# A change to a kernel

A Trainium2 kernel in Tile. Each change is traced through the code before it is run; then its result is given, and at the end why.

## The inputs

From the reference program:

~~~python
D_MODEL = 2048
BATCH = 1
SEQ = 512
DEPTH = 1
DEC_BATCH = 8
DEC_SEQ = 8
PAST_LEN = 512
PAGE_SIZE = 128
RET_HEADS = 4
RET_DK = 256
RET_DV = 256
RET_WIDTH = RET_HEADS * RET_DV
RET_CHUNK = 128
NSA_HEADS = 16
NSA_KV = 4
NSA_REP = NSA_HEADS // NSA_KV
HEAD_DIM = 64
NSA_WIDTH = NSA_HEADS * HEAD_DIM
CMP_LEN = 32
CMP_STRIDE = 16
CMP_HIDDEN = 256
SEL_BLK = 64
SEL_TOPK = 16
WINDOW = 512
WIN_QBLK = 128
SEL_QBLK = 32
SCALE = HEAD_DIM ** -0.5
D_MIX = RET_WIDTH + NSA_WIDTH
SPLITS = (RET_HEADS * RET_DK, RET_HEADS * RET_DK, RET_WIDTH, RET_WIDTH, NSA_WIDTH, 6 * NSA_KV * HEAD_DIM, 3 * NSA_HEADS)
D_IN = sum(SPLITS)
D_FF = 5632
CONV_W = 3
EPS = 1e-6
kernel_name = 'retnet_nsa_hymba_convffn_step'
_drawn_inputs = setup_inputs
def setup_inputs(seed: int = 0) -> dict:
    key = jax.random.key(seed)
    ks = iter(jax.random.split(key, 32))
    def nrm(shape, scale):
        return jax.random.normal(next(ks), shape, jnp.float32) * scale
    n_pages = PAST_LEN // PAGE_SIZE
    n_used = DEC_BATCH * n_pages
    n_pool = n_used + max(1, n_used // 4)
    win_buf = min(WINDOW, PAST_LEN)
    L = DEPTH
    return {
        'x_prompt': nrm((BATCH, SEQ, D_MODEL), 1.0),
        'x_sample': nrm((DEC_BATCH, DEC_SEQ, D_MODEL), 1.0),
        'cache_kv': nrm((L, n_pool, PAGE_SIZE, 4, NSA_KV, HEAD_DIM), 1.0),
        'cache_win': nrm((L, DEC_BATCH, win_buf, 2, NSA_KV, HEAD_DIM), 1.0),
        'state_ret': nrm((L, DEC_BATCH, RET_HEADS, RET_DK, RET_DV), 0.5),
        'state_conv': nrm((L, DEC_BATCH, CONV_W - 1, 2 * D_FF), 1.0),
        'page_table': jax.random.permutation(next(ks), n_pool)[:n_used].reshape(DEC_BATCH, n_pages).astype(jnp.int32),
        'g_attn': 1.0 + nrm((L, D_MODEL), 0.1),
        'w_in': nrm((L, D_MODEL, D_IN), D_MODEL ** -0.5),
        'q_norm': 1.0 + nrm((L, HEAD_DIM), 0.1),
        'k_norm_cmp': 1.0 + nrm((L, HEAD_DIM), 0.1),
        'k_norm_slc': 1.0 + nrm((L, HEAD_DIM), 0.1),
        'k_norm_win': 1.0 + nrm((L, HEAD_DIM), 0.1),
        'cmp_pe': nrm((L, 2, CMP_LEN, HEAD_DIM), 0.5),
        'cmp_w1': nrm((L, 2, CMP_LEN, HEAD_DIM, CMP_HIDDEN), (CMP_LEN * HEAD_DIM) ** -0.5),
        'cmp_b1': nrm((L, 2, CMP_HIDDEN), 0.01),
        'cmp_w2': nrm((L, 2, CMP_HIDDEN, HEAD_DIM), CMP_HIDDEN ** -0.5),
        'cmp_b2': nrm((L, 2, HEAD_DIM), 0.01),
        'ret_gn': 1.0 + nrm((L, RET_HEADS, RET_DV), 0.1),
        'w_out': nrm((L, D_MIX, D_MODEL), D_MIX ** -0.5),
        'g_ffn': 1.0 + nrm((L, D_MODEL), 0.1),
        'w_up': nrm((L, D_MODEL, 2 * D_FF), D_MODEL ** -0.5),
        'conv_w': nrm((L, CONV_W, 2 * D_FF), CONV_W ** -0.5),
        'conv_b': nrm((L, 2 * D_FF), 0.01),
        'w_down': nrm((L, D_FF, D_MODEL), D_FF ** -0.5),
    }
def setup_inputs(seed=0):
    import zlib
    import numpy as np
    out = dict(_drawn_inputs(seed))
    spreads = {}
    factors = {'q_norm': 3.494, 'k_norm_cmp': 8.0, 'cmp_b1': 8.0, 'cmp_b2': 8.0, 'conv_b': 8.0}
    for name, (base, spread) in spreads.items():
        noise = np.random.default_rng([zlib.crc32(name.encode()), seed]).standard_normal(out[name].shape)
        drawn = base * np.exp(spread * noise) if base else spread * noise
        out[name] = __import__('jax').numpy.asarray(drawn.astype(out[name].dtype))
    for name, factor in factors.items():
        out[name] = (out[name] * factor).astype(out[name].dtype)
    return out
~~~

## The kernel

This version passes the check below. Parts that the changes do not touch are left out, as marked.

~~~python
from collections import deque
from contextlib import ExitStack
import numpy as np
import concourse.bass as bass
from concourse import mybir
from concourse.bass import ds
F32 = mybir.dt.float32
F32R = mybir.dt.float32r
I32 = mybir.dt.int32
AF = mybir.ActivationFunctionType
ALU = mybir.AluOpType
AX = mybir.AxisListType
PSUM = bass.MemoryType.PSUM
DRAM = bass.MemoryType.DRAM
NT = 576
NP = 512
HB = 288
D_FF = 5632
EPS = 1e-6
# ... lines 20 to 26 stand in the diff
class Stream:
    def __init__(self, k, raw_bufs, ahead):
        self.k = k
        self.raws = {}
        self.raw_order = []
        self.raw_tiles = {}
        self.chunks = []
        self.loaded = 0
        self.prepped = self.split = 0
        self.late = None
        self.used = 0
        self.raw_bufs = raw_bufs
        self.ahead = ahead
        self.parts = {}
        self.last_use = {}
    def add(self, key, ap, shape, sub):
        if key not in self.raws:
            self.raws[key] = (ap, shape)
            self.raw_order.append(key)
        self.chunks.append((key, sub))
        self.last_use[key] = len(self.chunks) - 1
        return len(self.chunks) - 1
    def load(self):
        key = self.raw_order[self.loaded]
        ap, shape = self.raws[key]
        t = self.k.wpool.tile([128] + list(shape), F32, name="raw", tag="raw", bufs=self.raw_bufs)
        self.k.nc.sync.dma_start(out=t, in_=ap)
        self.raw_tiles[key] = t
        self.loaded += 1
    def _prep(self):
        key, sub = self.chunks[self.prepped]
        if key not in self.raw_tiles:
            self._lo()
        while key not in self.raw_tiles:
            self.load()
        src = sub(self.raw_tiles[key])
        w = src.shape[-1]
# ... lines 64 to 76 left out
        done = sum(1 for q in self.raw_order[:self.loaded] if self.last_use[q] < self.split)
        while self.loaded < len(self.raw_order) and self.loaded - done < self.raw_bufs:
            self.load()
    def get(self, j):
        if j >= self.prepped:
            self.prep_to(j + 1)
        if j >= self.split:
            self._lo()
        return self.parts.pop(j)
# ... lines 86 to 88 left out
class Clock:
    def __init__(self):
        self.at = {"pe": 0.0, "dve": 0.0, "act": 0.0, "pool": 0.0, "sync": 0.0}
        self.written, self.read = {}, {}
        self.last = 0.0
        self.busy = []
    def issue(self, eng, outs, ins, cost, dma=0.0):
# ... lines 96 to 98 left out
        for x in ins:
            t = max(t, self.written.get(x, -1e9) + 180)
        for x in outs:
            t = max(t, self.read.get(x, -1e9) + 180)
# ... lines 103 to 106 left out
        for x in ins:
            self.read[x] = max(self.read.get(x, 0.0), end)
        for x in outs:
            self.written[x] = end
# ... lines 111 to 123 left out
    def ready(self, *tiles):
        return max([self.written.get(t.tensor.name, 0.0) for t in tiles], default=0.0)
class Engine:
    def __init__(self, eng, clock, name, cost):
        self._eng, self._clock, self._name, self._cost = eng, clock, name, cost
    def __getattr__(self, f):
# ... lines 130 to 133 left out
        def call(*a, **kw):
# ... lines 135 to 141 left out
            self._clock.issue(self._name, [x.tensor.name for x in outs], [x.tensor.name for x in ins], c,
                              4.0 * outs[0].shape[0] * _n(outs[0]) if dma else 0.0)
            return fn(*a, **kw)
        return call
def _n(ap):
    n = 1
    for d in ap.shape[1:]:
# ... lines 149 to 165 left out
class ActCost:
    def __init__(self):
        self.table = None
    def __call__(self, f, a, kw):
        fn = a[2] if len(a) > 2 else kw.get("func")
        c = 1.0 * _n(a[0]) + (110 if kw.get("accum_out") is not None else 10)
# ... lines 172 to 177 left out
class Nc:
    def __init__(self, nc, clock):
        self.tensor = Engine(nc.tensor, clock, "pe", pe_cost)
        self.vector = Engine(nc.vector, clock, "dve", dve_cost)
        self.scalar = Engine(nc.scalar, clock, "act", ActCost())
        self.gpsimd = Engine(nc.gpsimd, clock, "pool", pool_cost)
        self.sync = Engine(nc.sync, clock, "sync", None)
class Thread:
    def __init__(self, gen, time, last):
        self.gen, self.time, self.last, self.eng, self.done = gen, time, last, "pe", False
class Kern:
    def __init__(self, tc, a, dbg=None, stop=None):
        self.clock = Clock()
        self.tc, self.nc, self.a = tc, Nc(tc.nc, self.clock), a
# ... lines 192 to 195 left out
        self.free = {}
        self.slots = {}
        self.held = set()
    def spawn(self, gen, now=False, first=False):
        k = self.clock
        th = Thread(gen, k.last + 180, k.last)
        self.threads.insert(0, th) if first else self.threads.append(th)
# ... lines 203 to 206 left out
        while not all(t.done for t in ths):
            yield WAIT
    def step(self, th):
        k = self.clock
        while True:
# ... lines 212 to 222 left out
            if d is WAIT:
                th.time = now + 20
                return False
            if d is NOW:
# ... lines 227 to 241 left out
    def runs(self, th):
        k = self.clock.at
        return th.time <= max(k["pe"], k[th.eng])
    def pump(self):
        k = self.clock.at
        for _ in range(6):
            if max(k["dve"], k["act"]) - k["pe"] > self.backlog:
                return
            for th in list(self.threads):
# ... lines 251 to 255 left out
    def until(self, ok):
        idle = 0
        while not ok():
            th = min(self.threads, key=lambda t: t.time)
            self.clock.at["pe"] = max(self.clock.at["pe"], th.time)
# ... lines 261 to 279 left out
    def split_ps(self, hi, lo, src, p):
        self.held.add(p.tensor.name)
        return self.spawn(self._split(hi, lo, src, p), first=True)
    def split_sb(self, hi, lo, src):
        return self.spawn(self._split(hi, lo, src), first=True)
    def _split(self, hi, lo, src, p=None):
        yield "act", src
        self.act(hi, src)
        yield "dve", hi
        self.sub(lo, src, hi.bitcast(F32))
        if p is not None:
            self.done(p)
    def mm(self, out, l, r, start, stop, **kw):
        self.nc.tensor.matmul(out, l, r, start=start, stop=stop, **kw)
    def mm3(self, out, l, r, start, stop, **kw):
        self.mm(out, l[0], r[0], start, False, **kw)
        self.mm(out, l[1], r[0], False, False, **kw)
        self.mm(out, l[0], r[1], False, stop, **kw)
    def tr(self, out, in_):
        k = in_.shape[0]
# ... lines 300 to 321 stand in the diff
    def done(self, t):
# ... lines 323 to 329 stand in the diff
    def halves(ps):
        return ps.rearrange("p (a b) -> p a b", a=2)[:, :, :HB]
    @staticmethod
    def h2(t):
        return t.rearrange("p (a b) -> p a b", a=2)
    def dram(self, name, shape):
        return self.dpool.tile(list(shape), F32, name=name)
    def gemm(self, tiles, on_kt=None, before=None, ahead=None):
        outs = [self.zp() for _ in tiles]
        nq = len(tiles[0][0])
        for q in range(nq):
            parts = [self.st.get(t[0][q]) for t in tiles]
            for i in range(4):
                if before:
                    before(tiles[0][2][4 * q + i])
                for t, o, (hi, lo) in zip(tiles, outs, parts):
                    kt = t[2][4 * q + i]
                    ahi, alo = self.acts[kt] if t[3] is None else t[3][kt]
# ... lines 348 to 362 left out
    def add_tile(self, w, kts, c0, M, key):
        ids = []
        for h in range(len(kts) // 8):
            r = kts[8 * h] * 128
            ap = w[r:r + 1024, c0:c0 + M].rearrange("(k p) c -> p k c", p=128)
            for s in range(2):
                ids.append(self.st.add((key, c0, r), ap, (8, M), lambda t, s=s: t[:, 4 * s:4 * s + 4, :]))
        return ids
    def add_pair(self, w, kts, c0, c1, key):
        ids = ([], [])
        for h in range(len(kts) // 8):
            r = kts[8 * h] * 128
            for s in range(2):
                for n, c in enumerate((c0, c1)):
                    ap = w[r:r + 1024, c:c + 128].rearrange("(k p) c -> p k c", p=128)
                    ids[n].append(self.st.add((key, c, h), ap, (8, 128), lambda t, s=s: t[:, 4 * s:4 * s + 4, :]))
        return ids
    def consts(self, xp):
# ... lines 381 to 387 left out
        load = nc.gpsimd.dma_start
        load(out=rows[0:16], in_=v("g_ffn", 128))
        load(out=rows[16:24], in_=a["ret_gn"].rearrange("l h (r c) -> (l h r) c", c=128))
        load(out=rows[24:28], in_=a["cmp_b1"].rearrange("l c (r p) -> (l c r) p", p=128))
        for i, n in enumerate(("q_norm", "k_norm_slc", "k_norm_win", "k_norm_cmp")):
            for s in range(2):
                load(out=rows[28 + i:29 + i, 64 * s:64 * s + 64], in_=a[n])
        for s in range(2):
            load(out=rows[32:34, 64 * s:64 * s + 64], in_=a["cmp_b2"].rearrange("l c d -> (l c) d"))
        load(out=rows[34:66], in_=a["cmp_pe"].rearrange("l c (k t) d -> (l c k) (t d)", t=2))
        self.page = cp.tile([1, 32], I32, name="page")
        load(out=self.page, in_=a["page_table"].rearrange("b p -> (b p)").rearrange("(o n) -> o n", o=1))
        self.eps = cp.tile([128, 1], F32, name="eps")
        nc.vector.memset(self.eps, EPS)
        self.half = cp.tile([128, 2], F32, name="half")
        nc.vector.memset(self.half, 0.0)
        for h in range(2):
            nc.vector.memset(self.half[64 * h:64 * h + 64, h:h + 1], 1.0)
# ... lines 406 to 416 stand in the diff
        self.nc.vector.tensor_scalar(self.qg8, self.vec[:, 44:45], 0.125, None, op0=ALU.mult)
    def root(self, out, in_, n):
        self.act(out, in_, AF.Sqrt, scale=1.0 / n, bias=self.eps[:in_.shape[0]])
        self.nc.vector.reciprocal(out, out)
    def x_start(self, xp):
        nc, a = self.nc, self.a
        self.xs, self.xT, self.xblock = [], [], {}
        for b, (k, n) in enumerate(XB):
            c = slice(128 * k, 128 * (k + n))
            x = xp.tile([128, 4, 128 * n], F32, name=f"x{b}")
            d = xp.tile([64, 128 * n], F32, name=f"d{b}")
            nc.sync.dma_start(out=x, in_=a["x_prompt"][0, :, c].rearrange("(t p) c -> p t c", p=128))
            nc.sync.dma_start(out=d, in_=a["x_sample"].rearrange("b t d -> (b t) d")[:, c])
            self.xs.append((x, d))
            self.xblock.update((k + i, (b, i)) for i in range(n))
            if b == 0:
                self.st.load()
                self.st.load()
# ... lines 435 to 441 stand in the diff
        x, d = self.xs[b]
        p = self.ps("fa")
# ... lines 444 to 450 stand in the diff
        hi = self.apool.tile([128, NT], F32R, name=f"ah{kt}", tag=f"ah{kt}")
        lo = self.apool.tile([128, NT], F32R, name=f"al{kt}", tag=f"al{kt}")
        xt = self.z("xt")
        g = self.vec[:, kt:kt + 1]
        self.act(xt[:, :NP], p)
        self.act(xt[:, NP:], self.px[:, 64 * i:64 * i + 64])
        self.act(hi, xt, scale=g)
        nc.vector.scalar_tensor_tensor(lo, xt, g, hi.bitcast(F32), op0=ALU.mult, op1=ALU.subtract)
        self.acts[kt] = (hi, lo)
        dst = self.dram(f"xT{kt}", (128, NT))
        nc.gpsimd.dma_start(out=dst, in_=xt)
        self.xT.append(dst)
        for _ in range(2 if kt % 2 else 1):
            if self.sums:
                self.x_sum(*self.sums.pop(0))
    def x_sum(self, b, t):
        x, d = self.xs[b]
        src, o = (x[:, t], self.ss[:, t, b:b + 1]) if t < 4 else (d, self.ssd[:, b:b + 1])
        j = self.junk[t == 4][:src.shape[0], :src.shape[1]]
# ... lines 470 to 473 left out
    def x_norm(self):
        nc = self.nc
        r = self.cpool.tile([128, 5], F32, name="xr")
        nc.vector.tensor_reduce(out=r[:, 0:4], in_=self.ss, axis=AX.X, op=ALU.add)
        nc.vector.tensor_reduce(out=r[:64, 4:5], in_=self.ssd, axis=AX.X, op=ALU.add)
# ... lines 479 to 481 left out
    def x_rstd(self, r):
        nc = self.nc
        p, pd = self.ps("fa"), self.ps("fa")
# ... lines 485 to 489 left out
    def ev(self, ps, M=128, scale=None):
        z = self.z()
        r = self.h2(self.rstd[:M])
        if scale is None:
# ... lines 494 to 498 left out
    def gates_done(self, ps):
# ... lines 500 to 507 left out
        p = yield from self.want("fa", hold=True)
# ... lines 509 to 513 left out
    def norms(self, sq, w, sel, n, use):
        H = sel.shape[1]
        yield "pe", *sq
        p = yield from self.want("fa", hold=True)
# ... lines 518 to 531 left out
        else:
# ... lines 533 to 537 left out
            if m > 8:
                sd = self.spool.tile([64, 128], F32, name="sd", tag="sd", bufs=2)
                self.act(sd.rearrange("p (c d) -> p c d", d=64), r[64:128, 8:10, None].to_broadcast([64, 2, 64]))
                src.append(sd)
            yield "pe", src[-1]
        for i in range(-(-w // 512)):
            p = yield from self.want("fa", hold=True)
            for t, x in enumerate(src[4 * i:4 * i + 4]):
                self.tr(p[:, 128 * t:128 * t + x.shape[0]], x)
# ... lines 547 to 557 left out
    def q_done(self, i, ps):
# ... lines 559 to 565 left out
        self.flags.add(f"q{i}")
        yield 0
    def kv_done(self, kind, gp, ps):
# ... lines 569 to 577 left out
        elif kind in ("k_cmp", "v_cmp"):
# ... lines 579 to 587 left out
            self.flags.add(f"xc{c}{gp}")
        yield "pe", z
        p = yield from self.want("fa", hold=True)
# ... lines 591 to 596 left out
        p = yield from self.want("fa", hold=True)
# ... lines 598 to 603 left out
        if kd < 4:
            o = a["kv_prompt"].rearrange("l b t k g d -> (l b t) k (g d)")[:, kd, cs]
            od = a["kv_sample"].rearrange("l b t k g d -> (l b t) k (g d)")[:, kd, cs]
            nc.gpsimd.dma_start(out=od, in_=sd)
        else:
            o = a["win_prompt"].rearrange("l b t k g d -> (l b t) k (g d)")[:, kd - 4, cs]
            od = a["win_sample"].rearrange("l b t k g d -> (l b) t k (g d)")
            for b in range(8):
                nc.gpsimd.dma_start(out=od[b, 504:512, kd - 4, cs], in_=sd[8 * b:8 * b + 8])
# ... lines 613 to 620 left out
        self.flags.add(f"{kind}{gp}")
# ... lines 622 to 624 left out
    def compress(self):
        nc, a = self.nc, self.a
        kv = a["cache_kv"][0].rearrange("n (p t) k g d -> n p t k (g d)", t=2)
        with ExitStack() as es:
# ... lines 629 to 637 left out
            def load_pages(c, b):
                pc = pool.tile([128, 2, 4, 2, 64], F32, name="pc", tag="pc", bufs=2)
                for i in range(4):
                    r = nc.sync.value_load(self.page[0:1, 4 * b + i:4 * b + i + 1], min_val=0,
                                           max_val=a["cache_kv"].shape[1] - 1)
# ... lines 643 to 652 left out
            for c in range(2):
# ... lines 654 to 656 left out
                for q in range(5):
                    if q < 4:
                        raws.append(pool.tile([128, 4, 256], F32, name="w1r", tag="pc", bufs=2))
# ... lines 660 to 665 left out
                for ch in range(3):
# ... lines 667 to 675 left out
                    for s in range(3):
# ... lines 677 to 683 left out
                        for gp in range(2):
                            o = slice(128 * s + 64 * gp, 128 * s + 64 * gp + 64)
                            if b < 8:
                                p = yield from self.want("fa")
# ... lines 688 to 692 left out
                                ths.append(self.split_ps(xh[:, :, o], xl[:, :, o], src, p))
                            else:
# ... lines 695 to 697 left out
                                ths.append(self.split_sb(xh[:, :, o], xl[:, :, o], src))
# ... lines 699 to 701 left out
                    for ht in range(2):
                        p = yield from self.want("fa", hold=True)
# ... lines 704 to 712 left out
                        if ch == 0:
                            nc.vector.tensor_tensor(biasv[:, c, ht:ht + 1], p[:, 384:385],
                                                    self.vec[:, 40 + 2 * c + ht:41 + 2 * c + ht], ALU.add)
# ... lines 716 to 718 left out
                    p = yield from self.want("fa", hold=True)
# ... lines 720 to 742 left out
                    else:
                        for s in range(ns):
                            yield "pe", o
                            p = yield from self.want("fa", hold=True)
# ... lines 747 to 752 left out
                        if ch == 2:
# ... lines 754 to 758 left out
                            p = yield from self.want("fa", hold=True)
# ... lines 760 to 764 left out
        self.flags.add("cmp")
# ... lines 766 to 775 left out
    def attend(self):
# ... lines 777 to 801 left out
        self.flags.add("att")
# ... lines 803 to 808 left out
    def att_group(self, pool, st, g, dc, blk):
# ... lines 810 to 830 left out
        for i, (kind, n) in enumerate(items):
# ... lines 832 to 835 left out
            if kind == "v":
# ... lines 837 to 841 left out
                vs.append(v)
            elif kind == "q":
# ... lines 844 to 850 left out
                q.append(t)
# ... lines 852 to 865 left out
    def att_cmp(self, pool, st, g, q, dc, blk):
# ... lines 867 to 875 left out
        p = yield from self.want("fa", hold=True)
# ... lines 877 to 890 left out
        p = yield from self.want("fa", hold=True)
# ... lines 892 to 896 left out
        nc.vector.tensor_tensor(pc[:, :512], p, bc.rearrange("p a r n -> p (a r n)"), ALU.add)
# ... lines 898 to 907 left out
        nc.vector.tensor_reduce(out=s, in_=pv, axis=AX.X, op=ALU.add)
# ... lines 909 to 919 left out
        p = yield from self.want("fa")
# ... lines 921 to 931 left out
    def att_scores(self, pool, st, dm, g, r, half):
# ... lines 933 to 944 left out
        for ql, (o, n) in enumerate(spans):
            qi = 2 * half + ql
            for br in range(2):
                yield "pe", *st["k", br], q
                p = yield from self.want("fa", hold=True)
                for i, k in enumerate(st["k", br]):
                    self.mm(p[:, :n], q[:, 128 * qi:128 * qi + 128], k[:, :n], i == 0, i == 1)
                ths.append(self.spawn(self.att_bias(P[:, br, o:o + n], p, th[:, 512 - n:], m[:, ql, br:br + 1]),
# ... lines 953 to 959 left out
    def att_bias(self, out, p, th, m):
        yield "dve", p, th
        self.nc.vector.tensor_tensor_reduce(out=out, in0=p[:, :th.shape[1]], in1=th, scale=1.0, scalar=-3e38,
                                            op0=ALU.add, op1=ALU.max, accum_out=m)
# ... lines 964 to 969 left out
    def att_values(self, pool, st, g, r, half, spans, P, m, ths):
# ... lines 971 to 988 left out
        while not self.take("tail"):
            yield WAIT
        yield P
        acc = None
        for br in range(2):
            pth = pool.tile([128, 4, 2, 128], F32R, name="pth", tag="pth")
            ptl = pool.tile([128, 4, 2, 128], F32R, name="ptl", tag="ptl")
            ths = []
            for ql, (o, n) in enumerate(spans):
                nb = n // 128
                p = yield from self.want("fa")
                for k in range(nb):
                    self.tr(p[:, 128 * k:128 * k + 128], P[:, br, o + 128 * k:o + 128 * k + 128])
                ths.append(self.split_ps(pth[:, :nb, ql], ptl[:, :nb, ql],
                                         p[:, :n].rearrange("p (a b) -> p a b", b=128), p))
            if br == 1:
                self.give(f"P{half}")
# ... lines 1006 to 1012 stand in the diff
                for pt in (pth, ptl):
                    self.mm(acc[:, 128 * ql:256], v[:, k].rearrange("p a d -> p (a d)"),
                            pt[:, k, ql:].rearrange("p a b -> p (a b)"), br == 0 and k == 0 and pt is pth, False)
            if br == 0:
                yield NOW
        vb, ph, pl = st["c", g]
        for pt in (ph, pl):
            self.mm(acc, vb[:, r].rearrange("p a d -> p (a d)"), pt[:, 256 * half:256 * half + 256], False, pt is pl)
        pair = ("mix", g, r // 2)
        if pair not in st:
            st[pair] = pool.tile([128, 512], F32, name="mx", tag="mx", bufs=2)
            st[pair, "n"] = 0
        mx = st[pair]
        t = self.z("fold")[0:64, :256]
        yield "act", acc
        self.act(t, acc[64:128])
        yield "dve", t
        par = r % 2
        nc.vector.tensor_tensor(mx[64 * par:64 * par + 64, 256 * half:256 * half + 256], acc[0:64], t, ALU.add)
        self.done(acc)
        self.give("tail")
        st[pair, "n"] += 1
        if all(st.get((("mix", g, i), "n")) == 4 for i in range(2)):
# ... lines 1036 to 1039 left out
    def decode(self):
# ... lines 1041 to 1043 left out
        with ExitStack() as es:
# ... lines 1045 to 1065 left out
            def fetch(b, n, br):
# ... lines 1067 to 1069 left out
                if br == 0:
                    for i in range(4):
                        r = nc.sync.value_load(self.page[0:1, 4 * b + i:4 * b + i + 1], min_val=0,
                                               max_val=a["cache_kv"].shape[1] - 1)
# ... lines 1074 to 1098 left out
        self.flags.add("dec")
        yield 0
    def dec_scores(self, pool, st, b, bias, qf, kn, gd, md):
# ... lines 1102 to 1108 left out
        for br in range(2):
# ... lines 1110 to 1114 left out
            for gp in range(2):
                yield r
                p = yield from self.want("fa")
                for i in range(4):
                    self.tr(p[:, 128 * i:128 * i + 128], r[:, i, 128 * gp:128 * gp + 128])
                ths.append(self.split_ps(kd[0][:, gp, o:o + 512], kd[1][:, gp, o:o + 512], p, p))
# ... lines 1121 to 1131 left out
            for hf in range(2):
                p = yield from self.want("fa", hold=True)
# ... lines 1134 to 1136 left out
                late.append(self.spawn(self.dec_bias(P, p, bias, m, br, hf, w), first=True))
# ... lines 1138 to 1144 left out
    def dec_bias(self, P, p, bias, m, br, hf, w):
# ... lines 1146 to 1148 left out
        add = lambda c0, c1, col: self.nc.vector.tensor_tensor_reduce(
            out=P[:, pc + c0:pc + c1], in0=p[:, c0:c1], in1=bias[:, pc + c0:pc + c1], scale=1.0,
            scalar=-3e38, op0=ALU.add, op1=ALU.max, accum_out=m[:, col:col + 1])
        add(0, e, 2 * br + hf)
        if e < w:
            add(e, w, 4)
        self.done(p)
    def dec_values(self, pool, st, b, P, m, late, mr, gd, md):
# ... lines 1157 to 1178 left out
        p = yield from self.want("fa")
        self.tr(p[:48, :128], P[:, 512:560])
        pm = [pool.tile([48, 128], F32R, name=f"pm{i}", tag=f"pm{i}") for i in range(2)]
        ths = [self.split_ps(pm[0], pm[1], p[:48, :128], p)]
        vm = [pool.tile([48, 256], F32R, name=f"vm{i}", tag=f"vm{i}") for i in range(2)]
        ths.append(self.split_sb(vm[0], vm[1], mr))
        O = None
        for br in range(2):
            r = st.pop(("r", 1, br, b))
            v = [pool.tile([128, 4, 256], F32R, name=f"v{i}", tag=f"v{i}") for i in range(2)]
            ths.append(self.split_sb(v[0], v[1], r))
            p = yield from self.want("fa")
            c0 = (0, 560)[br]
            for i in range(4):
                self.tr(p[:, 128 * i:128 * i + 128], P[:, c0 + 128 * i:c0 + 128 * i + 128])
            pt = [pool.tile([128, 4, 128], F32R, name=f"pt{i}", tag=f"pt{i}") for i in range(2)]
            ths.append(self.split_ps(pt[0].rearrange("p a b -> p (a b)"), pt[1].rearrange("p a b -> p (a b)"), p, p))
            yield from self.join(*ths)
# ... lines 1197 to 1203 stand in the diff
            yield NOW
        self.give("dp")
        od = pool.tile([128, 64], F32, name="od", tag="od", bufs=2)
        yield "act", O
        for g in range(4):
            rs = slice(32 * g, 32 * g + 32)
            if g % 2:
                self.act(od[rs], O[rs, 64 * g:64 * g + 64])
            else:
                nc.vector.tensor_copy(od[rs], O[rs, 64 * g:64 * g + 64])
        self.done(O)
        self.give("tail")
        yield "pe", od
        p = yield from self.want("fa", hold=True)
        self.tr(p[:64, :128], od)
        yield "act", p
        pv = p[:64, :128].rearrange("p (i q t) -> p q i t", i=8, q=2)
        self.act(md[0:64, :, 8 * b:8 * b + 8], pv[:, 0])
# ... lines 1222 to 1224 left out
    def ret_done(self, kind, h, half, ps):
        nc = self.nc
        z = self.ev(ps, scale=0.0625 if kind == "k" else None)
        key = (kind, h)
        if half == 0:
            self.rd[key] = self.dram(f"r{kind}{h}", (128, 2 * NT))
        d = self.rd[key]
        if kind in "qk":
# ... lines 1233 to 1245 left out
            gt(z, z, x1, ALU.add)
# ... lines 1247 to 1252 left out
        if half == 1:
            self.flags.add(f"r{kind}{h}")
        yield 0
    def retention(self):
# ... lines 1257 to 1275 left out
        self.flags.add("ret")
        yield 0
    def ret_head(self, pool, h, zeta, bm, xi, dmk, qx):
# ... lines 1279 to 1299 left out
        for e in range(2):
            ths.append(self.split_sb(q[0][:, e], q[1][:, e], qf[e]))
# ... lines 1302 to 1309 left out
        for j in range(4):
            n = 512 - 128 * j
            p = yield from self.want("fa", hold=True)
# ... lines 1313 to 1315 left out
            sm.append([pool.tile([128, n], F32R, name=f"s{i}", tag=f"s{i}{j}") for i in range(2)])
            ths.append(self.spawn(self.ret_decay(p, dret[:, :n], sm[j]), first=True))
            yield NOW
        p = yield from self.want("fa", hold=True)
# ... lines 1320 to 1334 left out
        for j2 in range(2):
            p = yield from self.want("fa")
# ... lines 1337 to 1341 left out
            ths.append(self.split_ps(v[0][:, 2 * j2:2 * j2 + 2], v[1][:, 2 * j2:2 * j2 + 2], pv, p))
            yield NOW
        p = yield from self.want("fa", hold=True)
# ... lines 1345 to 1354 left out
        p = yield from self.want("fa", hold=True)
# ... lines 1356 to 1371 left out
        for e in range(2):
            p = yield from self.want("fa", hold=True)
# ... lines 1374 to 1378 left out
        for j2 in range(2):
            p = yield from self.want("fa", hold=True)
# ... lines 1381 to 1394 left out
        for d in range(2):
            p = yield from self.want("fa", hold=True)
# ... lines 1397 to 1417 left out
    def ret_gate(self, pool, h, of):
# ... lines 1419 to 1427 left out
            yield from self.put_mix(2 * h + e, 0, x, NT)
        self.flags.add(f"mix{h}")
        self.give("of")
        self.give("done")
    def copy_out(self, out, src, p):
        yield "act", p
        self.act(out, src)
        self.done(p)
    def ret_decay(self, p, decay, out):
        m, n = decay.shape
        f = self.z("sf")[:m, :n]
        yield "dve", p, decay
        self.nc.vector.tensor_tensor(f, p[:m, :n], decay, ALU.mult)
        self.done(p)
        yield "act", f
        self.act(out[0], f)
        yield "dve", out[0]
        self.sub(out[1], f, out[0].bitcast(F32))
# ... lines 1446 to 1452 stand in the diff
                yield WAIT
            yield "act", S[b]
            self.act(sh, S[b])
            kb = pool.tile([128, 256], F32R, name="kb", tag="kb")
            self.act(kb, kd.bitcast(F32), scale=bm[:, b:b + 1])
            yield "dve", sh
            self.sub(sl, S[b], sh.bitcast(F32))
            yield "pe", sl, kb
            for d in range(2):
                for t in (sh, sl):
                    self.mm(od, qx[:, d, b], t[:, d], b == 0 and d == 0 and t is sh, b == 7 and d == 1 and t is sl)
            if b == 0:
                self.mm3(od[0:64], sd, [t[0:64] for t in vd], False, False)
            p = yield from self.want("fa", hold=True)
            for d in range(2):
                for i in range(2):
                    self.mm(p[:, 256 * d:256 * d + 256], kb[:, 128 * d:128 * d + 128], vd[i],
                            d == 0 and i == 0, i == 1, skip_group_check=True)
            self.spawn(self.ret_state(h, b, S, p, load_state), first=True)
        t = self.z("fold")[:64, :256]
        yield "act", od
        self.act(t, od[64:128])
        yield "dve", t
        nc.vector.tensor_tensor(t, od[0:64], t, ALU.add)
        self.done(od)
# ... lines 1478 to 1486 left out
        p = yield from self.want("fa", hold=True)
# ... lines 1488 to 1493 left out
    def ret_state(self, h, b, S, p, load_state):
        sn = self.z("sn")[:, :512]
        yield "dve", p
        self.nc.vector.scalar_tensor_tensor(sn, S[b].rearrange("p a b -> p (a b)"), GAM[h] ** 8, p,
                                            op0=ALU.mult, op1=ALU.add)
# ... lines 1499 to 1522 left out
    def part_done(self, ot, ps, x):
        h = self.z("hx")
        self.nc.vector.tensor_tensor(self.h2(h), self.halves(ps), self.h2(x), ALU.add)
        self.nc.gpsimd.dma_start(out=self.xT[ot], in_=h)
    def out_done(self, ot, ps, x):
        nc = self.nc
        h = self.hT[:, ot]
        nc.vector.tensor_tensor(self.h2(h), self.halves(ps), self.h2(x), ALU.add)
# ... lines 1531 to 1534 left out
        else:
            nc.vector.tensor_tensor(self.ssq, self.ssq, sq, ALU.add)
    def split_h(self, kt, k):
        hi, lo = self.slot(k)
        g = self.vec[:, 16 + kt:17 + kt]
        self.act(hi, self.hT[:, kt], scale=g)
        self.nc.vector.scalar_tensor_tensor(lo, self.hT[:, kt], g, hi.bitcast(F32), op0=ALU.mult, op1=ALU.subtract)
        self.acts[kt] = (hi, lo)
    def second_norm(self):
        def use(i, r):
            if i:
                self.nc.vector.tensor_copy(self.rstd[:, NP:NT], r[:, 64:128])
            else:
                self.nc.vector.tensor_copy(self.rstd[:, :NP], r)
        yield from self.norms([self.ssq], NT, self.ones, 2048, use)
    def ffn_consts(self):
        nc, a = self.nc, self.a
        pool = self.fpool
        self.cw = pool.tile([128, 4, 88], F32, name="cw")
        for j in range(4):
            t = self.z("cwr")
# ... lines 1556 to 1562 stand in the diff
        self.prev = pool.tile([128, 88, 16], F32, name="prev")
        src = a["state_conv"][0].rearrange("b r (f p) -> f (b r) p", p=128)
        for i in range(11):
            t = self.z("pvr")
# ... lines 1567 to 1573 stand in the diff
        self.U = [[pool.tile([128, FW], F32, name=f"u{i}{s}") for s in range(2)] for i in range(2)]
        for i in range(2):
            for s in range(2):
                nc.gpsimd.memset(self.U[i][s][:, 0:2], 0.0)
        yield 0
    def conv(self, f, s, ps):
        nc = self.nc
        c = 44 * s + f
        U = self.U[f % 2][s]
        r = self.rstd
        tt = nc.vector.tensor_tensor
        d = U[:, NP + 2:FW].rearrange("p (b i) -> p b i", i=10)
        tt(U[:, 2:2 + HB], ps[:, :HB], r[:, :HB], ALU.mult)
        tt(U[:, 2 + HB:2 + NP], ps[:, 512:512 + NP - HB], r[:, HB:NP], ALU.mult)
        tt(d[:, :, 2:10], ps[:, 512 + NP - HB:512 + HB].rearrange("p (b t) -> p b t", b=8),
           r[:, NP:NT].rearrange("p (b t) -> p b t", b=8), ALU.mult)
        nc.gpsimd.tensor_copy(d[:, :, 0:2], self.prev[:, c].rearrange("p (b r) -> p b r", b=8))
        if f % 7 == 0:
# ... lines 1592 to 1594 left out
    def gated(self, f):
        nc = self.nc
        w, C = self.cw, []
        for s in range(2):
# ... lines 1599 to 1603 left out
            for j in range(2):
                nc.vector.scalar_tensor_tensor(t, U[:, j:j + FW - 2], w[:, j, c:c + 1], t, op0=ALU.mult, op1=ALU.add)
            if s == 0:
                yield "act", t
                self.act(t, t, AF.Silu)
            C.append(t)
        A, B = C
        g = self.z("g")
        yield "dve", A, B
        nc.vector.tensor_tensor(g[:, :NP], A[:, :NP], B[:, :NP], ALU.mult)
        d = lambda t: bass.AP(tensor=t.tensor, offset=t[:, NP + 2:NP + 3].offset, ap=[t.ap[0], [10, 8], [1, 8]])
        nc.vector.tensor_tensor(g[:, NP:NT].rearrange("p (b t) -> p b t", b=8), d(A), d(B), ALU.mult)
        hi = self.fpool.tile([128, NT], F32R, name="gh", tag="gh", bufs=5)
        lo = self.fpool.tile([128, NT], F32R, name="gl", tag="gl", bufs=5)
        yield "act", g
        self.act(hi, g)
        yield "dve", hi
        self.sub(lo, g, hi.bitcast(F32))
        self.gs[f] = (hi, lo)
    def tails(self, f, s):
# ... lines 1624 to 1630 stand in the diff
        self.act(t, p[:126, :128])
        self.done(p)
        d = self.dram(f"ct{f}{s}", (126, 128))
        nc.gpsimd.dma_start(out=d, in_=t)
        cols = slice((44 * s + f - n + 1) * 128, (44 * s + f + 1) * 128)
        d = d.rearrange("(k j) p -> k j p", j=7)[:, :n]
        for rows, dst in ((slice(0, 2), a["conv_prompt"][0, 0]),
                          (slice(2, 18), a["conv_sample"][0].rearrange("b r c -> (b r) c"))):
            nc.gpsimd.dma_start(out=dst[:, cols].rearrange("k (j p) -> k j p", p=128), in_=d[rows])
    def down_done(self, ot, ps, last):
        nc = self.nc
        h = self.h2(self.hT[:, ot])
        nc.vector.tensor_tensor(h, self.halves(ps), h, ALU.add)
        if last:
            self.spawn(self.store_y(ot))
    def store_y(self, ot):
        nc, a = self.nc, self.a
        h = self.hT[:, ot]
        yt = self.fpool.tile([128, 4, 128], F32, name="yt", tag="yt", bufs=2)
        yd = self.fpool.tile([64, 128], F32, name="yd", tag="yd", bufs=2)
        p = yield from self.want("fa")
        for t in range(4):
# ... lines 1653 to 1659 stand in the diff
        nc.sync.dma_start(out=a["y_prompt"][0, :, c].rearrange("(t p) c -> p t c", p=128), in_=yt)
        nc.sync.dma_start(out=a["y_sample"].rearrange("b t d -> (b t) d")[:, c], in_=yd)
        yield 0
    def run(self):
        tc, nc, a = self.tc, self.nc, self.a
        with ExitStack() as es:
            pool = lambda n, **kw: es.enter_context(tc.tile_pool(name=n, bufs=1, **kw))
            self.dpool = pool("scr", space=DRAM)
            self.psum = pool("ps", space=PSUM)
            self.cpool = pool("consts")
            self.wpool = pool("w")
            self.apool = pool("acts")
            self.zpool = es.enter_context(tc.tile_pool(name="zs", bufs=8))
            es.enter_context(tc.manual_schedule())
            self.acts = [None] * 16
            self.st = Stream(self, 2, 4)
            w_in, w_out, w_up, w_down = a["w_in"][0], a["w_out"][0], a["w_up"][0], a["w_down"][0]
            K16 = list(range(16))
            plan = []
            for kind in ("k_cmp", "v_cmp"):
                for gp in range(2):
                    plan.append(("kv", kind, gp, 5120 + 256 * KIND[kind] + 128 * gp))
            plan.append(("gates", None, None, 6656))
            for gp in range(2):
                for kind in ("k_slc", "k_win", "v_slc", "v_win"):
                    plan.append(("kv", kind, gp, 5120 + 256 * KIND[kind] + 128 * gp))
                for i in range(4):
                    plan.append(("q", 4 * gp + i, None, 4096 + 512 * gp + 128 * i))
            for h in range(4):
                for kind, c0 in (("q", 0), ("k", 1024), ("v", 2048)):
                    for half in range(2):
                        plan.append(("ret", kind, (h, half), c0 + 256 * h + 128 * half))
            rg = [("ret", "g", (h, half), 3072 + 256 * h + 128 * half) for h in range(4) for half in range(2)]
            plan += rg
            pair = list(zip(plan, self.add_pair(w_in, K16, plan[0][3], plan[1][3], "in")))
            jobs = [(p, self.add_tile(w_in, K16, p[3], 48 if p[0] == "gates" else 128, "in")) for p in plan[2:]]
            n_up = 44
            outs = [[self.add_tile(w_out, list(range(k, k + 8)), 128 * o, 128, "out") for o in range(16)]
                    for k in (8, 0)]
            ups, downs = [], []
            for f in range(44):
                ups.append([self.add_tile(w_up, K16, c, 128, "up") for c in (128 * f, D_FF + 128 * f)])
                if f % 4 == 0 and f:
                    downs.append(self.add_down(w_down, f // 4 - 1))
            downs.append(self.add_down(w_down, 10))
            self.rstd = self.cpool.tile([128, NT], F32, name="rstd")
            with tc.tile_pool(name="xp", bufs=1, side="right") as xp:
                self.consts(xp)
                self.x_start(xp)
                self.x_tile(0)
                self.x_tile(1)
                self.st.prep_to(1)
                self.x_tile(2)
                self.st.prep_to(2)
                norm = []
                def before(kt):
                    if 3 <= kt + 2 < 16:
                        self.x_tile(kt + 2)
                    if kt == 11:
                        while self.sums:
                            self.x_sum(*self.sums.pop(0))
                        norm.append(self.x_norm())
                    if kt == 15:
                        self.x_rstd(norm[0])
                    if kt % 4 < 2:
                        self.st.prep_to(2 * (kt // 4) + kt % 4 + 3)
# ... lines 1726 to 1731 stand in the diff
            pp = self.ppool
            self.spool = pp
            self.cos = pp.tile([128, NT], F32, name="cos", tag="cos")
            self.sin = pp.tile([128, NT], F32, name="sin", tag="sin")
            nc.sync.dma_start(out=self.cos, in_=a["c_cos"])
            nc.sync.dma_start(out=self.sin, in_=a["c_sin"])
            self.qdec = pp.tile([128, 8, 64], F32, name="qdec")
            self.kdec = pp.tile([128, 2, 2, 64], F32, name="kdec")
            self.kcd = [pp.tile([128, 2, 8, 32], F32R, name=f"kcd{i}") for i in range(2)]
            self.kcp = pp.tile([128, 4, 32], F32, name="kcp")
            self.vcp = pp.tile([128, 4, 64], F32, name="vcp")
            self.qs, self.ks, self.vs, self.vdec, self.xcs, self.rd = {}, {}, {}, {}, {}, {}
            self.mixh = [self.dram(f"mixh{k}", (128, NT)) for k in range(16)]
            self.mixl = [self.dram(f"mixl{k}", (128, NT)) for k in range(16)]
            for (p, ids), ps in zip(pair, first):
                self.add_post(self.kv_done(p[1], p[2], ps))
            self.spawn(self.background())
# ... lines 1749 to 1771 left out
            for ot in range(16):
                ps, = self.gemm([(outs[0][ot], 128, list(range(8, 16)), self.mixs)])
                self.part_done(ot, ps, x.pop(0))
                x.append(self.xload(ot + 2, pp, ("cos", "sin")))
# ... lines 1776 to 1783 left out
    def finish(self, es, outs, ups, downs):
# ... lines 1785 to 1791 left out
        K16 = list(range(16))
        for ot in range(16):
# ... lines 1794 to 1796 left out
            x.append(self.xload(ot + 2, self.fpool, ("x0", "C1")))
# ... lines 1798 to 1804 left out
        for f in range(44):
# ... lines 1806 to 1810 left out
            self.until(lambda: rest is None or rest.done)
# ... lines 1812 to 1831 left out
    def add_down(self, w, c):
        ids = []
        for o2 in range(8):
            ap = w[512 * c:512 * c + 512, 256 * o2:256 * o2 + 256].rearrange("(k p) c -> p k c", p=128)
            for s in range(2):
                ids.append(self.st.add(("down", c, o2), ap, (4, 256), lambda t, s=s: t[:, :, 128 * s:128 * s + 128]))
# ... lines 1838 to 1883 left out
def kernel(**inputs):
# ... lines 1885 to 1889 left out
    for name, x in [(n, np.ascontiguousarray(inputs[n])) for n in _INS] + list(constants().items()):
        arrays[name] = x
        aps[name] = nc.dram_tensor(name, x.shape, mybir.dt.from_np(x.dtype), kind="ExternalInput").ap()
    for name, shape in _OUTS:
        aps[name] = nc.dram_tensor(name, shape, F32, kind="ExternalOutput").ap()
# ... lines 1895 to 1898 left out
~~~

## The check

Each version is built for the chip and then run in the instruction-level simulator with its race detector on. The run must end, and the outputs must be finite and agree with the reference within bounds. A version can fail by a data race, a semaphore race, a deadlock, NaN or inf, wrong values, a read of memory that it has not written, or a refusal by the build. The simulator fills memory that was never written with NaN and refuses most reads of bytes that still belong to an earlier tile. Tile gives a tile its slot at its first write; tiles of one tag take their slots in the order in which the code first writes them, while other ready work may be reordered; a deadlock over slots is found when the kernel is built. The race detector takes semaphore waits and drains, with what follows from them, as order. Queue order serves between TensorE's matmuls and transposes, except in the row-tile case below; on another engine it does not order a compute instruction's write after an earlier compute instruction's read, whatever the distance. It also counts as data races, when nothing orders them, two engines on one PSUM bank and 32-partition quadrant, reads included; two matmuls from different row tiles of one tiling mode into one bank and quadrant; and two Pool instructions in which different Q7 cores both read or both write the same 16 partitions, the cores being counted from each operand's start partition. A wait on an engine's compute instruction covers its earlier compute instructions. Most reads of SBUF or PSUM bytes last written under another tensor's name are refused, padding included.

## Change 1, to the kernel above

~~~diff
--- before.py
+++ after.py
@@ -20,7 +20,7 @@
 FW = 594
 XB = ((0, 2), (2, 2), (4, 4), (8, 4), (12, 4))
 WAIT, NOW = object(), object()
-PSB = {"fa": 3, "f2": 1, "zp": 2}
+PSB = {"fa": 4, "zp": 2}
 KIND = {"k_cmp": 0, "v_cmp": 1, "k_slc": 2, "v_slc": 3, "k_win": 4, "v_win": 5}
 GAM = [1.0 - 2.0 ** (-5.0 - h) for h in range(4)]
 SLOPE = [float(2.0 ** (-8.0 * (h + 1) / 16.0)) for h in range(16)]
@@ -300,22 +300,34 @@
         self.nc.tensor.transpose(out, in_, self.ident[:k, :k])
     def z(self, name="z"):
         return self.zpool.tile([128, NT], F32, name=name, tag="z")
-    def ps(self, tag, shape=(128, 512)):
-        t = self.psum.tile(list(shape), F32, name=tag, tag=tag, bufs=PSB[tag])
-        self.slots.setdefault(tag, deque(maxlen=PSB[tag])).append(t.tensor.name)
+    def ps(self, tag):
+        if tag == "zp":
+            t = self.psum.tile([128, 1024], F32, name=tag, tag=tag, bufs=PSB[tag])
+            self.slots.setdefault(tag, deque(maxlen=PSB[tag])).append(t.tensor.name)
+            return t
+        i = min(range(PSB[tag]), key=lambda i: self.bank_free(tag, i))
+        t = self.psum.tile([128, 512], F32, name=tag, tag=f"{tag}{i}", bufs=1)
+        self.slots[tag, i] = t.tensor.name
         return t
+    def bank_free(self, tag, i):
+        s = self.slots.get((tag, i))
+        if s is None:
+            return i - 10.0
+        if s in self.held:
+            return 1e18
+        return max(self.clock.read.get(s, 0.0), self.clock.written.get(s, 0.0))
     def slot_free(self, tag):
+        if tag == "fa":
+            return min(self.bank_free(tag, i) for i in range(PSB[tag]))
         s = self.slots.get(tag, ())
         if len(s) < PSB[tag]:
             return 0.0
-        if s[0] in self.held:
-            return 1e18
         return max(self.clock.read.get(s[0], 0.0), self.clock.written.get(s[0], 0.0))
-    def want(self, tag, shape=(128, 512), hold=False):
+    def want(self, tag, hold=False):
         yield tag
         while self.slot_free(tag) + 180 > self.clock.at["pe"]:
             yield tag
-        t = self.ps(tag, shape)
+        t = self.ps(tag)
         if hold:
             self.held.add(t.tensor.name)
         return t
@@ -323,7 +335,7 @@
         self.held.discard(t.tensor.name)
     def zp(self):
         free = self.slot_free("zp")
-        t = self.ps("zp", (128, 1024))
+        t = self.ps("zp")
         self.clock.read[t.tensor.name] = free
         return t
     @staticmethod
@@ -406,11 +418,11 @@
         self.ones = cp.tile([128, 1], F32, name="ones")
         nc.vector.memset(self.ones, 1.0)
         self.vec = cp.tile([128, 82], F32, name="vec")
-        p = self.ps("f2")
+        p = self.ps("fa")
         self.tr(p[:, :16], ga)
         self.act(self.vec[:, :16], p[:, :16])
     def more_consts(self):
-        p = self.ps("f2")
+        p = self.ps("fa")
         self.tr(p[:, :66], self.rows)
         self.act(self.vec[:, 16:82], p[:, :66])
         self.qg8 = self.cpool.tile([128, 1], F32, name="qg8")
@@ -435,7 +447,7 @@
         self.ss = xp.tile([128, 4, len(XB)], F32, name="ss")
         self.ssd = xp.tile([64, len(XB)], F32, name="ssd")
         self.junk = [xp.tile([128, 512], F32, name=f"junk{i}") for i in range(2)]
-        self.sums = []
+        self.sums, self.px = [], None
     def x_tile(self, kt):
         nc = self.nc
         b, i = self.xblock[kt]
@@ -444,7 +456,10 @@
         for t in range(4):
             self.tr(p[:, 128 * t:128 * t + 128], x[:, t, 128 * i:128 * i + 128])
         if i == 0:
-            self.px = self.ps("f2")
+            if self.px:
+                self.done(self.px)
+            self.px = self.ps("fa")
+            self.held.add(self.px.tensor.name)
             for n in range(XB[b][1]):
                 self.tr(self.px[:, 64 * n:64 * n + 64], d[:, 128 * n:128 * n + 128])
             self.sums += [(b, t) for t in range(5)]
@@ -1006,7 +1021,7 @@
             yield from self.join(*ths)
             yield "pe", pth, ptl
             if br == 0:
-                acc = yield from self.want("f2", (128, 256), hold=True)
+                acc = yield from self.want("fa", hold=True)
             v = st["v", g][br]
             for k in range(2 * half + 2):
                 ql = 0 if k <= 2 * half else 1
@@ -1197,7 +1212,7 @@
             st["fetch"](b + 1, 1, br)
             yield "pe", v[1], pt[1]
             if br == 0:
-                O = yield from self.want("f2", (128, 256), hold=True)
+                O = yield from self.want("fa", hold=True)
                 self.mm3(O, pm, vm, True, False)
             for i in range(4):
                 self.mm3(O, [t[:, i] for t in pt], [t[:, i] for t in v], False, br == 1 and i == 3)
@@ -1446,7 +1461,7 @@
     def ret_samples(self, pool, h, S, load_state, kd, sd, vd, bm, qx, of, ths):
         nc, a = self.nc, self.a
         yield from self.join(*ths)
-        od = yield from self.want("f2", (128, 256), hold=True)
+        od = yield from self.want("fa", hold=True)
         for b in range(8):
             sh, sl = [pool.tile([128, 2, 256], F32R, name=f"S{i}", tag=f"S{i}") for i in range(2)]
             while b not in S:
@@ -1556,7 +1571,7 @@
             src = a["conv_w"][0, j] if j < 3 else a["conv_b"][0]
             nc.sync.dma_start(out=t[:88, :128], in_=src.rearrange("(f p) -> f p", p=128))
             yield t
-            p = yield from self.want("f2")
+            p = yield from self.want("fa")
             self.tr(p[:, :88], t[:88, :128])
             nc.vector.tensor_copy(self.cw[:, j], p[:, :88])
             yield 0
@@ -1567,7 +1582,7 @@
             for j in range(8):
                 nc.sync.dma_start(out=t[16 * j:16 * j + 16, :128], in_=src[8 * i + j])
             yield t
-            p = yield from self.want("f2")
+            p = yield from self.want("fa")
             self.tr(p[:, :128], t[:, :128])
             nc.vector.tensor_copy(self.prev[:, 8 * i:8 * i + 8].rearrange("p a b -> p (a b)"), p[:, :128])
             yield 0
@@ -1624,7 +1639,7 @@
         nc, a = self.nc, self.a
         n = f % 7 + 1
         yield self.cst[s]
-        p = yield from self.want("f2", hold=True)
+        p = yield from self.want("fa", hold=True)
         self.tr(p[:126, :128], self.cst[s].rearrange("p k j -> p (k j)"))
         t = self.fpool.tile([126, 128], F32, name="ct", tag="ct", bufs=2)
         yield "act", p
@@ -1653,7 +1668,7 @@
             self.tr(p[:, 128 * t:128 * t + 128], h[:, 128 * t:128 * t + 128])
         self.act(yt, p.rearrange("p (a b) -> p a b", a=4))
         yield 0
-        p = yield from self.want("f2")
+        p = yield from self.want("fa")
         self.tr(p[:64, :128], h[:, NP:NT])
         nc.vector.tensor_copy(yd, p[:64, :128])
         c = slice(128 * ot, 128 * ot + 128)
@@ -1726,6 +1741,7 @@
                     elif kt % 4 == 2:
                         self.st._lo()
                 first = self.gemm([(ids, 128, K16, None) for p, ids in pair], before=before, ahead=1)
+                self.done(self.px)
                 self.more_consts()
             mid = es.enter_context(ExitStack())
             self.ppool = mid.enter_context(tc.tile_pool(name="nsa", bufs=1, side="right"))
~~~

### Trace

1. The hunks in order.
- `PSB`: "fa" 3 to 4, "f2" removed, "zp" stays 2.
- `ps`/`bank_free`/`slot_free`/`want`/`zp`: "fa" becomes four tags `fa0`..`fa3` with `bufs=1` each, chosen by clock time. The `shape` argument disappears and every "fa" tile is [128, 512]. The held test leaves the "zp" path.
- `consts`, `more_consts`: the transposes of `ga` and `rows` move to "fa".
- `x_start`, `x_tile`: `self.px` starts as None, and is held and released per block.
- `att_values`, `dec_values`, `ret_samples`: `acc`, `O` and `od`, formerly (128, 256) "f2" tiles, become "fa" tiles.
- `ffn_consts` (twice), `tails`, `store_y`: "f2" becomes "fa".
- `run`: `self.done(self.px)` before `more_consts`.

2. PSUM space. Before: 3 banks of "fa", 1 of "f2", and 2 "zp" tiles of 4096 bytes, which is 4 banks, 8 in all. After: 4 + 4 = 8. A [128, 512] F32 tile is 2048 bytes, exactly one bank. Space closes at 8 of 8.

3. The "zp" path. `t = self.ps("zp")` still makes [128, 1024] and appends to a deque of length 2. Is the dropped `held` test needed? Every printed `held.add` concerns a tile from `want`, `self.px`, or `split_ps`, and all printed calls of those use "fa". Nothing printed holds a "zp" tile, so the test was idle there.

4. First trips of `ps("fa")`. No slot exists, so `bank_free` gives -10, -9, -8, -7. `consts` takes `fa0`. In `x_tile(0)`, `fa0` now has a modelled time that is not negative, so `p` takes `fa1`; then `i == 0`, `self.px` is None, and px takes `fa2` and is held. `x_tile(1)` takes `fa3`. `x_tile(2)` starts block 1: `p` takes the oldest unheld bank, the old px is released, and a new px is taken.

5. Is the old px still to be read when released? Its last read is `self.act(xt[:, NP:], self.px[:, 64 * i:64 * i + 64])` of the block's last `kt`, issued in the preceding `x_tile` call. A later tile on that bank therefore waits only for instructions issued earlier. The hold spans the block, and `p` of the same call is chosen while the old px is still held. This closes.

6. Two allocations before any use: `p, pd = self.ps("fa"), self.ps("fa")` in `x_rstd`. By `kt == 15` all four banks have names, one of them the held px. The first call records the new tile's name in `self.slots[tag, i]`. That name has no entry in `clock.read` or `clock.written`, so `bank_free` returns max(0.0, 0.0) = 0.0. The other unheld banks hold positive times, and px gives 1e18. The second call therefore picks the same `i`: `p` and `pd` both fall in one tag with `bufs=1`. The old rotation over three slots gave them two.

7. Does that hang? A slot is given at first write. If the last use of `p` comes after the first write of `pd` on the same engine, with `tc.manual_schedule()` in force, `pd` needs a slot that only a later instruction on that engine frees, and the build finds a deadlock. If `p` is finished with before `pd` is written, it is only slower. Lines 485 to 489, which hold those uses, are left out. The collision of slots is firm; the hang is likely but not shown.

8. `acc` in `att_values`. `acc = yield from self.want("fa", hold=True)` now returns [128, 512], and the printed users follow unchanged. The first products write `acc[:, 128 * ql:256]`, with explicit bounds: for ql = 0 256 columns against `pt[:, k, 0:]` of 2 x 128 = 256, for ql = 1 128 against 128. These fit.

9. The next one is bare: `self.mm(acc, vb[:, r]..., pt[:, 256 * half:256 * half + 256], False, pt is pl)`. The output is the whole tile, 512 columns; the moving operand has 256. `mm` passes `out` straight to `nc.tensor.matmul`, and no slice intervenes. Outside the DoubleRow modes a matmul yields one output column per moving column, so the operands disagree.

10. The readers of `acc` disagree also. `t = self.z("fold")[0:64, :256]` and `self.act(t, acc[64:128])`: output 256 columns, input 512. The `tensor_tensor` adds `acc[0:64]`, 64 x 512, to `t`, 64 x 256, into 256 columns of `mx`. Could `Engine` trim them? Its printed call ends in `return fn(*a, **kw)` with the arguments as they are. No printed line narrows them.

11. `O` in `dec_values`: `self.mm3(O, pm, vm, True, False)` has `vm` of [48, 256] against `O` of 512 columns. The mismatch is the same, on the very first product. The later reads `O[rs, 64 * g:64 * g + 64]` stay below column 256 and fit.

12. `od` in `ret_samples`: `self.mm(od, qx[:, d, b], t[:, d], ...)` has 256 moving columns; `self.act(t, od[64:128])` has 256 out, 512 in. All three former (128, 256) tiles lost their width while every use relied on it.

13. Remaining sites. `ffn_consts` reads `p[:, :88]` and `p[:, :128]`, `tails` `p[:126, :128]`, and `store_y` `p[:64, :128]`, each sliced. In `store_y` the first `p` is read by `self.act(yt, ...)` before the second `want`, so the bank may be reused in order.

14. Weighing. Two faults stand. The shape mismatches in steps 9 to 12 are certain from printed lines and are met as the instruction is being built, when operand shapes are compared. The possible slot cycle in `x_rstd` lies earlier in the program, but slots are assigned when the traced kernel is scheduled on leaving the context, after tracing, and its deciding lines are unseen. The forecast is a refusal by the build over a 512-column output against 256-column operands, with the slot deadlock as the rival.

Verdict before the run: the build refuses it (chance of passing: 3 in 100).

### Result

The version was refused by the build.

~~~text
AssertionError: matmul output free dimension mismatch: expected 256 (rhs free dimension), but got 512
  line 214, in step: d = next(th.gen)
  line 1035, in att_values: self.mm(acc, vb[:, r].rearrange("p a d -> p (a d)"), pt[:, 256 * half:256 * half + 256], False, pt is pl)
  line 293, in mm: self.nc.tensor.matmul(out, l, r, start=start, stop=stop, **kw)
  line 144, in call: return fn(*a, **kw)
~~~

## Trying a fix

Steps 9 to 12 found this fault. In the message 512 is the width of `acc` in `att_values` and 256 that of `pt[:, 256 * half:256 * half + 256]`. `O` and `od` carry the same slip. Step 6's shared bank in `x_rstd`, not reached by this message, is mended too, as is the like choice in `x_tile`.

~~~diff
--- before.py
+++ after.py
@@ -459,5 +459,7 @@
             if self.px:
                 self.done(self.px)
+            self.held.add(p.tensor.name)
             self.px = self.ps("fa")
+            self.done(p)
             self.held.add(self.px.tensor.name)
             for n in range(XB[b][1]):
@@ -497,5 +499,8 @@
     def x_rstd(self, r):
         nc = self.nc
-        p, pd = self.ps("fa"), self.ps("fa")
+        p = self.ps("fa")
+        self.held.add(p.tensor.name)
+        pd = self.ps("fa")
+        self.done(p)
         for t in range(4):
             self.tr(p[:, 128 * t:128 * t + 128], r[:, t:t + 1].to_broadcast([128, 128]))
@@ -1022,5 +1027,5 @@
             yield "pe", pth, ptl
             if br == 0:
-                acc = yield from self.want("fa", hold=True)
+                acc = (yield from self.want("fa", hold=True))[:, :256]
             v = st["v", g][br]
             for k in range(2 * half + 2):
@@ -1213,5 +1218,5 @@
             yield "pe", v[1], pt[1]
             if br == 0:
-                O = yield from self.want("fa", hold=True)
+                O = (yield from self.want("fa", hold=True))[:, :256]
                 self.mm3(O, pm, vm, True, False)
             for i in range(4):
@@ -1462,5 +1467,5 @@
         nc, a = self.nc, self.a
         yield from self.join(*ths)
-        od = yield from self.want("fa", hold=True)
+        od = (yield from self.want("fa", hold=True))[:, :256]
         for b in range(8):
             sh, sl = [pool.tile([128, 2, 256], F32R, name=f"S{i}", tag=f"S{i}") for i in range(2)]
~~~

The three views restore the 256 columns that all printed users expect, and a view keeps its tensor's name, so `done` still releases the bank. The brief holds keep `pd` off `p` and `px` off an unread `p`; at most two banks are held then, of four. PSUM stays at 8 banks. The main risk is a thread starved of "fa" banks while one of `acc`, `O` or `od` stays held, since three banks remain; that seems enough. Chance of passing: 80 in 100.

The patched version passed the check.

The run confirms that the three views cure the fault; it did not run on a chip. All "fa" moves of the change stay. The holds in `x_rstd` and `x_tile` are precautions: no run tested them alone, and that in `x_rstd` guesses at uses of `p` and `pd` that are left out, save the loop that writes `p`. The feared starvation for banks did not occur.

## Why change 1 failed

Outside the DoubleRow modes, a matmul's output free dimension must equal that of its right operand. The rule is the build's own check of operand shapes, met while `att_values` is traced. Before the change `want("f2", (128, 256), hold=True)` gave each of these tiles the width that its bare uses rely on. Dropping the `shape` argument took that away, and the products that slice `acc` themselves could not show it.

On a chip. The build refuses this version, so no program exists and nothing reaches a chip.

The trace in hindsight. The forecast was right. Step 9 decided it, naming the very call in the message. Steps 11 and 12 found the other two sites, which the patched version also views at 256 columns.

Step 12 overstates in its last clause: not every use relied on the old width, since the first products into `acc` and the reads of `O` are sliced, as steps 8 and 11 say. Step 7's "likely" was a guess, because the uses of `p` and `pd` in `x_rstd` are left out; the fix's diff prints only the loop that writes `p`. The refusal came during tracing, before slots are assigned, and the patched version keeps the two tiles apart, so neither run shows such a hang. Step 5 checks the old px but not whether the new one could take the bank of `p`; the patched version holds `p` there. Step 14's order of events, operand shapes compared during tracing, is borne out by the traceback.

To carry over. When a change moves a buffer to a shared pool with a larger fixed shape, check every use that passes the tile whole: matmul outputs and elementwise reads that relied on the old width need an explicit slice, at each use or once where the tile is taken.
